# A change to a kernel

A Trainium2 kernel in Tile. Each change is traced through the code before it is run; then its result is given, and at the end why.

## The inputs

From the reference program:

~~~python
D_MODEL = 1024
BATCH = 1
SEQ = 128
DEPTH = 1
DEC_BATCH = 1
DEC_SEQ = 1024
PAST_LEN = 128
GRID_W = 64
MLA_HEADS = 8
Q_RANK = 384
KV_RANK = 256
NOPE_DIM = 64
ROPE_DIM = 32
MLA_V_DIM = 64
ROPE_BASE = 10000.0
Q_BLOCK = 128
MLA_SCALE = (NOPE_DIM + ROPE_DIM) ** -0.5
MLSTM_HEADS = 4
MLSTM_DK = 128
MLSTM_DV = 256
MLSTM_CHUNK = 64
FFN_HIDDEN = ((8 * D_MODEL // 3 + 255) // 256) * 256
EPS = 1e-6
IN_SIZES = (Q_RANK, KV_RANK, ROPE_DIM,
            MLSTM_HEADS * MLSTM_DK, MLSTM_HEADS * MLSTM_DK, MLSTM_HEADS * MLSTM_DV,
            4 * MLSTM_HEADS, MLSTM_HEADS * MLSTM_DV, 2 * D_MODEL)
N_IN = Q_RANK + KV_RANK + ROPE_DIM + 2 * MLSTM_HEADS * MLSTM_DK + 2 * MLSTM_HEADS * MLSTM_DV + 4 * MLSTM_HEADS + 2 * D_MODEL
kernel_name = "hybrid_mla_mlstm_diffusion_step"
~~~

The reference program's inputs, by name, type and shape:

~~~text
x_prompt: float32 [1, 128, 1024]
x_sample: float32 [1, 1024, 1024]
cache_ckv: float32 [1, 1, 128, 256]
cache_krope: float32 [1, 1, 128, 32]
state_C: float32 [1, 1, 2, 4, 256, 128]
state_n: float32 [1, 1, 2, 4, 128]
state_m: float32 [1, 1, 2, 4]
c: float32 [1, 1024]
c_ctx: float32 [1024]
w_mod: float32 [1, 1024, 6144]
b_mod: float32 [1, 6144]
g_norm_mix: float32 [1, 1024]
w_in: float32 [1, 1024, 5808]
b_gates: float32 [1, 16]
g_q_norm: float32 [1, 384]
w_uq: float32 [1, 384, 768]
g_kv_norm: float32 [1, 256]
w_ukv: float32 [1, 256, 1024]
g_mlstm_norm: float32 [1, 1024]
w_o_mla: float32 [1, 512, 1024]
w_o_mlstm: float32 [1, 1024, 1024]
w_out: float32 [1, 1024, 1024]
g_norm_ffn: float32 [1, 1024]
w_ffn_in: float32 [1, 1024, 5632]
w_ffn_out: float32 [1, 2816, 1024]
g_final: float32 [1024]
~~~

## The kernel

This version passes the check below. Parts that the changes do not touch are left out, as marked.

~~~python
import contextlib
import numpy as np
import concourse.bass as bass
import concourse.tile as tile
from concourse import mybir
from concourse.masks import make_identity
F32 = mybir.dt.float32
R32 = mybir.dt.float32r
I32 = mybir.dt.int32
AF = mybir.ActivationFunctionType
ALU = mybir.AluOpType
AX = mybir.AxisListType
# ... lines 13 to 19 left out
T = TP + TS
NCH = T // P
CW = 384
# ... lines 23 to 27 left out
HA = 8
# ... lines 29 to 46 left out
class K:
# ... lines 48 to 51 left out
    def nm(self, s):
        self.n += 1
        return f"{s}_{self.n}"
    def hi(self, out, in_, scale=None):
        if scale is None:
# ... lines 57 to 62 left out
    PB = {("ps1", "mm"): 6, ("ps1", "mx"): 2,
          ("ps2", "mm"): 2, ("ps2", "p1"): 4, ("ps2", "p3"): 2, ("ps3", "mx"): 3, ("ps3", "st"): 2, ("ps3", "pv"): 2, ("ps3", "mm"): 1, ("ps4", "mm"): 6, ("ps4", "m6"): 2}
    def bank(self, pool, tag):
        return pool.tile([P, 512], F32, name=self.nm(tag), tag=tag, bufs=self.PB[(pool.name, tag)])
    def load_w(self, src, kt, w, bufs=None):
        nc = self.nc
        n = kt * w
        raw = self.wp.tile([P, n], F32, name=self.nm("wr"), tag="wr", bufs=self.wb[0])
        nc.sync.dma_start(raw, src)
        h = self.wp.tile([P, n], R32, name=self.nm("wh"), tag="wo", bufs=self.wb[1])
        l = self.wp.tile([P, n], R32, name=self.nm("wl"), tag="wo", bufs=self.wb[1])
        self.hi(h, raw)
        self.lo(l, raw, h)
        return (h.rearrange("p (k f) -> p k f", k=kt), l.rearrange("p (k f) -> p k f", k=kt))
    def mm3(self, out, lhs, rhs, first, last):
        mm = self.nc.tensor.matmul
        mm(out, lhs[0], rhs[0], start=first, stop=False)
        mm(out, lhs[0], rhs[1], start=False, stop=False)
        self.pe = mm(out, lhs[1], rhs[0], start=False, stop=last).ins
    def gemm_tile(self, w, x, evac, pool, tag, chunks=CHUNKS, m=P, f0=0):
        kt = len(x)
        for ci, (c0, cw) in enumerate(chunks):
            ps = self.bank(pool, tag)
# ... lines 86 to 101 left out
    def rsqrt(self, ssq, width, n, pool):
# ... lines 103 to 108 left out
        for _ in range(3):
# ... lines 110 to 113 left out
    def row_rstd(self, rbc, acc, n, pool, pp, tag, chunks=CHUNKS):
        nc = self.nc
        for c0, cw in chunks:
            nt = -(-cw // P)
            at = [min(i * P, cw - P) for i in range(nt)]
            st = self.bank(pp, tag)
            for i in range(nt):
                nc.tensor.matmul(st[:, i:i + 1], acc[:, c0 + at[i]:c0 + at[i] + P], self.ones[:, 0:1],
                                 start=True, stop=True)
            r = pool.tile([P, nt], F32, name=self.nm("r"), tag="rs_o")
            self.rstd(r, st[:, :nt], nt, n, pool)
# ... lines 125 to 127 left out
            bc = self.bank(pp, tag)
# ... lines 129 to 140 left out
    def modulate(self, raw, t, sc, sh, k):
        nc = self.nc
        nc.vector.tensor_scalar(raw[:, :TP], t[:, :TP], sc[:, k, 0:1], sh[:, k, 0:1], op0=ALU.mult, op1=ALU.add)
        nc.vector.tensor_scalar(raw[:, TP:], t[:, TP:], sc[:, k, 1:2], sh[:, k, 1:2], op0=ALU.mult, op1=ALU.add)
# ... lines 145 to 171 left out
    def dram(self):
# ... lines 173 to 181 left out
        self.d_qn = t([HA * NOPE, T], F32, name="d_qn")
        self.d_qr = t([HA * ROPE, T], F32, name="d_qr")
        self.d_ko = t([HA * NOPE, NK], F32, name="d_ko")
        self.d_vo = t([HA, P, NCH + 1, AV], F32, name="d_vo")
# ... lines 186 to 191 left out
    def wstream(self, specs, ahead=2, prime=False):
        raws = []
        def load(i):
            src, kt, w = specs[i]
            raw = self.wp.tile([P, kt * w], F32, name=self.nm("wr"), tag="wr", bufs=self.wb[0])
            self.nc.sync.dma_start(raw, src)
            raws.append(raw)
# ... lines 199 to 202 left out
        for i, (_, kt, w) in enumerate(specs):
# ... lines 204 to 210 left out
    def tick(self, n=1):
        while n and self.q:
            try:
                next(self.q[0])
# ... lines 215 to 224 left out
    def rows(self, rbc, acc, n, pool, pp, tag):
# ... lines 226 to 229 left out
        st = self.bank(pp, tag)
        for i in range(nt):
            nc.tensor.matmul(st[:, i:i + 1], acc[:, at[i]:at[i] + P], self.ones[:, 0:1], start=True, stop=True)
        r = pool.tile([P, nt], F32, name=self.nm("r"), tag="rs_o")
        self.rstd(r, st[:, :nt], nt, n, pool)
        yield
        for b in range(0, nt, 2):
# ... lines 237 to 241 left out
            bc = self.bank(pp, tag)
# ... lines 243 to 251 left out
    def inputs(self):
        es = contextlib.ExitStack
        rb, ps, mm = es(), es(), es()
        self.q = []
        self.stores = []
        self.arB = rb.enter_context(self.pool("arB", side="right"))
# ... lines 258 to 263 left out
        pp = self.pp = ps.enter_context(self.tc.tile_pool(name="ps1", bufs=1, space=PSUM, reuse_waits="tile"))
# ... lines 265 to 268 left out
        self.sp = mm.enter_context(self.pool("u"))
        self.mp = mm.enter_context(self.pool("m"))
# ... lines 271 to 288 left out
        self.z2(mm)
    def start(self, vp):
        nc, a, pp = self.nc, self.a, self.pp
# ... lines 292 to 308 left out
        def gemv(b, q, w):
            if q == 0:
                gb[b] = self.bank(pp, "mx")[0:2]
            for k in range(2):
                nc.tensor.matmul(gb[b], self.silc[:, 2 * q + k, :], w[:, k], start=q + k == 0, stop=q + k == 4)
        def params(b):
# ... lines 315 to 317 left out
            pm = self.bank(pp, "mx")[:, 0:8].rearrange("p (f j) -> p f j", j=2)
# ... lines 319 to 335 left out
        for _ in self.rows(rbc, acc, D, sp, pp, "mm"):
            pass
# ... lines 338 to 341 left out
        loadv = lambda h, j: wv.__setitem__((h, j), next(vws))
# ... lines 343 to 379 left out
        def vmm(h, c, k):
            if k == 0:
                ps[c] = self.bank(pp, "mm")
# ... lines 383 to 408 left out
        for h in range(HM):
            for grp in (GA, GB):
                for k in range(KD):
                    if h == 0 and grp is GA and k < 4:
# ... lines 413 to 415 left out
                    if grp is GB and k in (3, 7) and h + 1 < HM:
                        loadv(h + 1, k // 4)
                    if h and grp is GA:
# ... lines 419 to 452 left out
    def z_lat(self, x):
# ... lines 454 to 456 left out
        def lat_pair(names, ws, sq, acc):
            def dst(g):
# ... lines 459 to 461 left out
                return [R[nm][:, col(j, g)] for nm, _ in names for j in range(2)]
            def done(g):
                for nm, _ in names:
# ... lines 465 to 479 left out
    def norm(self, zs, acc, off, row):
        nc = self.nc
        yield from self.rows(acc, acc, len(zs) * P, self.sp, self.pp, "mx")
# ... lines 483 to 489 left out
    def z_qk(self, h, x):
        nc, a, pp = self.nc, self.a, self.pp
# ... lines 492 to 497 left out
        def rest():
            q, k = t
            nc.sync.dma_start(self.d_q[:, :, h, :].rearrange("c p t -> p c t"), q.rearrange("p (c t) -> p c t", c=NCH))
            for n, (c0, cw) in enumerate(CHUNKS):
                m = cw // P
                sb = self.bank(pp, "mx")
                tb = self.bank(pp, "mx")
# ... lines 505 to 509 left out
                st = self.M(4 if (h + n) % 2 else 2, [P, 2, CW], "sst")
                for j, src in enumerate((sb, tb)):
                    nc.scalar.activation(st[:, j], src[:, :cw], AF.Copy, scale=KSCALE)
                    nc.sync.dma_start(self.d_s[c0 // P:c0 // P + m, :, j, h * P:(h + 1) * P].rearrange("c p t -> p c t"),
                                      st[:, j].rearrange("p (c t) -> p c t", c=m))
# ... lines 515 to 586 left out
    def gates(self):
        nc, a, o, pp = self.nc, self.a, self.o, self.pp
        V, S = nc.vector, nc.scalar
        M = self.M(4, [P, T], "g")
# ... lines 591 to 595 left out
        I, F, A, U, L, Z, N, E = (g() for _ in range(8))
# ... lines 597 to 622 left out
        for r, st, _ in dirs:
            V.tensor_tensor_scan(A[r][:, ::st], self.ones[r], F[r][:, ::st], 0.0, op0=ALU.mult, op1=ALU.add)
        yield
        V.scalar_tensor_tensor(I, I, bi, A, op0=ALU.add, op1=ALU.subtract)
        for r, st, _ in dirs:
            V.tensor_tensor_scan(F[r][:, ::st], Z[r], I[r][:, ::st], NEG, op0=ALU.add, op1=ALU.max)
        nc.gpsimd.memset(GB, 0.0)
        for r, _, e in dirs:
# ... lines 631 to 636 left out
        ps = self.bank(pp, "mx")
# ... lines 638 to 648 left out
        ps = self.bank(pp, "mx")
# ... lines 650 to 661 left out
        for r, _, e in dirs:
# ... lines 663 to 668 left out
        tp = self.bank(pp, "mx")
# ... lines 670 to 672 left out
        db = self.bank(pp, "mx")
        nc.tensor.matmul(db[:, 0:NR], self.ones[0:NR], Z[:, 0:NR], start=True, stop=True)
        S.copy(self.dec, db[:, 0:NR])
    def lat_kv(self):
        self.ckv = []
        raw = []
        for f, (sh, sl) in enumerate(((3, 5), (2, 4))):
            h, l = self.M(sh, [P, T], "lh", R32), self.M(sl, [P, T], "ll", R32)
            self.ckv.append((h, l))
            for c0, cw in CHUNKS:
                raw.append((f, slice(c0, c0 + cw)))
        ld = []
        for n in range(len(raw) + 2):
            if n < len(raw):
                w = self.bp.tile([P, CW], F32, name=self.nm("wl"), tag="sr" if n % 2 else "mj")
                self.nc.sync.dma_start(w, self.d_lat[raw[n][0]][:, raw[n][1]])
                ld.append(w)
            if n >= 2:
                (h, l), c, w = self.ckv[raw[n - 2][0]], raw[n - 2][1], ld[n - 2]
# ... lines 692 to 694 left out
    def stage(self):
        if self.half is None:
            self.sn = 1 - self.sn
            self.half = self.M(self.sn, [P, 2, GT], "st")
# ... lines 699 to 702 left out
    def proj(self):
# ... lines 704 to 709 left out
        w = next(ws)
        cc, cch, ccl = (self.sp.tile([P, 2, P], dt, name=n, tag="u2", bufs=self.ub)
                        for n, dt in (("cc", F32), ("cch", R32), ("ccl", R32)))
        nc.sync.dma_start(cc, a["c_ckv"])
        self.hi(cch, cc)
        self.lo(ccl, cc, cch)
        cckv = [(cch[:, k], ccl[:, k]) for k in range(2)]
        ckv = self.ckv
        for p in range(4):
            t = None
            def put(ps, c0, cw):
                nc.scalar.copy(t[:, c0 % GT:c0 % GT + cw], ps[:, :cw])
            for i, ch in enumerate(self.HC):
                if i % 2 == 0:
                    t = self.stage()
                self.gemm_tile(w, ckv, put, *self.fps, chunks=[ch])
                if i % 2:
                    self.store(self.d_ko[p * P:(p + 1) * P, ch[0] - HT:ch[0] + HT], t)
                if i == 1:
                    wn = next(ws)
                yield
            t = self.sp.tile([P, TP], F32, name=self.nm("kc"), tag="u2", bufs=self.ub)
            self.gemm_tile(w, cckv, put, *self.fps, chunks=[(0, P)])
            self.store(self.d_ko[p * P:(p + 1) * P, T:], t)
            w = wn
            yield
        for g in range(2):
            for i in range(NCH + 1):
                x, c = (ckv, i * P) if i < NCH else (cckv, 0)
                ps = self.bank(*self.fps)
                for k in range(2):
                    self.mm3(ps[:, :256], (x[k][0][:, c:c + P], x[k][1][:, c:c + P]), (w[0][:, k, :], w[1][:, k, :]),
                             k == 0, k == 1)
                if i % 2 == 0:
                    v = self.stage()[:, 0:4 * P].rearrange("p (h c v) -> p h c v", h=4, c=2)
                nc.scalar.copy(v[:, :, i % 2], ps[:, :256].rearrange("p (h v) -> p h v", h=4))
                if i % 2:
                    self.store(self.d_vo[4 * g:4 * g + 4, :, i - 1:i + 1, :].rearrange("h p c v -> p h c v"), v)
                if i == 4:
                    wn = next(ws)
                yield
            w = wn
        for b in range(2):
            zq = []
            for f in range(3):
                t = self.M(2 + f, [P, 2, GT], "zq", R32)
                zq.append((t[:, 0], t[:, 1]))
                for j in range(2):
                    zr = self.sp.tile([P, HT], F32, name=self.nm("zr"), tag="u2", bufs=self.ub)
                    nc.sync.dma_start(zr, self.d_lat[2 + f][:, b * GT + j * HT:b * GT + (j + 1) * HT])
                    c = slice(j * HT, (j + 1) * HT)
                    self.hi(t[:, 0, c], zr)
                    self.lo(t[:, 1, c], zr, t[:, 0, c])
            cs = self.M(5, [P, 2, GT], "cs")
            nc.sync.dma_start(cs, a["ropeq"][:, :, b * GT:(b + 1) * GT])
            def evac(ps, c0, cw):
                nc.scalar.activation(t[:, c0:c0 + cw], ps[:, :cw], AF.Copy, scale=SCALE)
            for p in range(4):
                t = self.stage()
                for i, ch in enumerate(self.HC[:2]):
                    self.gemm_tile(w, zq, evac, *self.fps, chunks=[ch])
                    if i == 0:
                        wn = next(ws)
                    yield
                self.store(self.d_qn[p * P:(p + 1) * P, b * GT:(b + 1) * GT], t)
                w = wn
            for p in range(2):
                t = self.stage()
                for i, (c0, cw) in enumerate(self.HC[:2]):
                    r = [self.sp.tile([P, HT], F32, name=self.nm("rp"), tag="u2", bufs=self.ub) for _ in range(2)]
                    for e in range(2):
                        self.gemm_tile(w, zq, lambda ps, c0, cw: nc.vector.tensor_mul(r[e], ps[:, :cw], cs[:, e, c0:c0 + cw]),
                                       *self.fps, chunks=[(c0, cw)], f0=e * P)
                        if e == 0 and i == 0:
                            wn = next(ws, None)
                        yield
                    nc.gpsimd.tensor_tensor(t[:, c0:c0 + cw], r[0], r[1], op=ALU.add)
                self.store(self.d_qr[p * P:(p + 1) * P, b * GT:(b + 1) * GT], t)
                w = wn
    def fill(self, n=1):
        with self.tc.issue_after(self.pe):
# ... lines 791 to 798 stand in the diff
        with self.pool("ml", side="right") as mp, self.tc.tile_pool(name="ps2", bufs=1, space=PSUM, reuse_waits="tile") as pp:
            self.fps = (pp, "mm")
            self.neg = mp.tile([P, 2, P], F32, name="neg")
            nc.sync.dma_start(self.neg, a["neg"])
            steps = [(d, 0, False, d == 1) for d in range(2)]
            for t in range(8):
                steps.append((0, 1 + t, True, t >= 4))
                steps.append((1, 8 - t, True, t >= 4))
            n = len(steps)
            ld, fr, po = {}, {}, {}
            self.hb, self.Vt = {}, {}
            C = None
            for i in range(-3, n + 1):
                def load(i=i):
                    if i + 3 < n:
                        ld[i + 3] = self.mload(i + 3, *steps[i + 3], mp)
                    self.flush(2)
                if i < 0:
                    load()
                if i == -2:
                    self.fill(self.FILL[0])
                if i == n - self.END:
                    self.fill(99)
                    self.flush()
# ... lines 823 to 830 stand in the diff
                if 0 <= i + 1 < n:
                    work, fr[i + 1] = self.mfront(*steps[i + 1], *ld.pop(i + 1))
                    side.append(work)
                if i - 1 >= 0 and po[i - 1]:
                    side.append(self.mpost(steps[i - 1][1], *po.pop(i - 1), mp, pp))
                if i == -1:
                    C = mp.tile([P, 8, VW], F32, name="C")
                    nc.sync.dma_start(C, a["st_C"])
                if 0 <= i < n:
                    po[i] = self.mback(*steps[i], *fr.pop(i), C, mp, pp, side, load)
                for w in side:
                    for _ in w:
                        pass
            self.flush()
    def mload(self, i, d, c, carried, second, mp):
        nc = self.nc
        eng = nc.gpsimd if i < 1 else nc.sync
        N = mp.tile([P, HM, P], F32, name=self.nm("N"), tag="N", bufs=4)
        eng.dma_start(N, self.d_nm[0, d, :, c].partition_broadcast(P))
        S = mp.tile([P, 2, HM * P], F32, name=self.nm("S"), tag="S", bufs=4)
        eng.dma_start(S, self.d_s[c])
        Q = W = None
        if c not in self.Vt:
            V = self.Vt[c] = mp.tile([P, HM, VW], F32, name=f"V{c}")
            nc.gpsimd.memset(V[:, :, DV:VW], 1.0)
            eng.dma_start(V[:, :, 0:DV], self.d_v[c])
        if carried:
            Q = mp.tile([P, HM, P], F32, name=self.nm("Q"), tag="Q", bufs=4)
            eng.dma_start(Q, self.d_q[c])
            W = self.wp.tile([P, HM, P], F32, name=self.nm("W"), tag="ws", bufs=3)
            eng.dma_start(W, self.d_nm[1, d, :, c].partition_broadcast(P))
        return S, N, Q, W
    def mfront(self, d, c, carried, second, S, E, Q, W):
        nc = self.nc
        G = nc.gpsimd
        r = 64 * d + c
        h4 = lambda t: t.rearrange("p (h t) -> p h t", h=HM)
        last = c == (NCH - 1 if d == 0 else 1)
        K = None if last else h4(S[:, 1])
        def work():
            G.tensor_tensor(E, E, self.neg[:, d:d + 1, :].broadcast_to([P, HM, P]), op=ALU.add)
            if carried:
                G.tensor_tensor(Q, Q, W, op=ALU.mult)
            yield
            for h in range(HM):
                nc.scalar.activation(E[:, h], E[:, h], AF.Exp, bias=self.tok[:, 2, r + 9 * h:r + 9 * h + 1])
            if not last:
                G.tensor_tensor(K, K, self.tok[:, 1, r:r + 28:9].unsqueeze(2).broadcast_to([P, HM, P]), op=ALU.mult)
            yield
            nc.vector.tensor_mul(E, E, h4(S[:, 0]))
        return work(), (E, Q, K)
    def mback(self, d, c, carried, second, A, Q, K, C, mp, pp, side, load):
        nc = self.nc
        r0 = 64 * d + c
        if second:
            out = self.hb[c]
        else:
            out = self.hb[c] = mp.tile([P, HM, DV], F32, name=self.nm("h"), tag="h", bufs=8)
        V = self.Vt[c]
        ssq = mp.tile([P, HM], F32, name=self.nm("ssq"), tag="ssq", bufs=2)
        den = mp.tile([P, HM, 1], F32, name=self.nm("den"), tag="den", bufs=2)
        Co = None if carried else mp.tile([P, HM, VW], F32, name=self.nm("Co"), tag="Co", bufs=2)
        mm = nc.tensor.matmul
        for h in range(HM):
            r = 4 * d + h
            if h % 2 == 0:
                pd = pp.tile([P, 2, 512], F32, name=self.nm("p1"), tag="p1", bufs=2)
            p1 = pd[:, h % 2, :VW]
            self.pe = mm(p1, A[:, h], V[:, h], start=True, stop=not carried).ins
            if carried:
                mm(p1, Q[:, h], C[:, r], start=False, stop=True)
            if K is not None:
                p3 = self.bank(pp, "p3")[:, :VW]
                self.pe = mm(p3, K[:, h], V[:, h], start=True, stop=True).ins
                if carried:
                    nc.vector.scalar_tensor_tensor(C[:, r], C[:, r], self.dec[:, r0 + 9 * h:r0 + 9 * h + 1], p3,
                                                   op0=ALU.mult, op1=ALU.add)
                else:
                    nc.scalar.copy(Co[:, h], p3)
            self.fill(self.FILL[1 + h])
            if h == 0:
                load()
            for w in side:
                next(w, None)
            if h % 2 == 1:
                dn, dh = pd[:, :, DV], den[:, h - 1:h + 1, 0]
                nc.vector.scalar_tensor_tensor(dh, dn, -1.0, self.tok[:, 0, r0 + 9 * h - 9:r0 + 9 * h + 1:9], op0=ALU.mult, op1=ALU.max)
                nc.vector.tensor_tensor(dh, dn, dh, op=ALU.max)
                nc.vector.reciprocal(dh, dh)
                for i in (h - 1, h):
                    if second:
                        nc.vector.scalar_tensor_tensor(out[:, i], pd[:, i % 2, 0:DV], den[:, i], out[:, i], op0=ALU.mult, op1=ALU.add)
                    else:
                        nc.scalar.activation(out[:, i], pd[:, i % 2, 0:DV], AF.Copy, scale=den[:, i])
        if not carried:
            self.store(self.o["C"][d], Co)
        return (out, ssq) if second else None
    def mpost(self, c, out, ssq, mp, pp):
        nc = self.nc
        sgs = []
        for g in range(2):
            sgs.append(mp.tile([P, 4, P], F32, name=self.nm("sg"), tag="sg", bufs=4))
            nc.sync.dma_start(sgs[g], self.d_z[4 * g:4 * g + 4, :, c * P:(c + 1) * P].rearrange("f p t -> p f t"))
        for h in range(HM):
            s = mp.tile([P, DV], F32, name=self.nm("hsq"), tag="hsq")
            nc.scalar.activation(s, out[:, h], AF.Square, accum_out=ssq[:, h:h + 1])
        yield
        r = self.rsqrt(ssq, HM, DV, mp)
        yield
        for h in range(HM):
            nc.scalar.activation(out[:, h], out[:, h], AF.Copy, scale=r[:, h:h + 1])
        yield
        for g in range(2):
            tp = self.bank(pp, "mm")
            for i in range(4):
                f = 4 * g + i
                nc.tensor.transpose(tp[:, i * P:(i + 1) * P], out[:, f // 2, (f % 2) * P:(f % 2 + 1) * P], self.ident)
            sl = slice(4 * g, 4 * g + 4)
            sg = sgs[g]
            nc.vector.tensor_mul(sg, sg, tp.rearrange("p (f t) -> p f t", f=4))
            self.store(self.d_hm[sl, :, c * P:(c + 1) * P].rearrange("f p t -> p f t"), sg)
            yield
    def operands(self, pool):
        q = pool.tile([QK + 1, 2, T], R32, name=self.nm("q"))
        k = pool.tile([QK + 1, 2, NK], R32, name=self.nm("k"))
        v = pool.tile([P, NCH + 1, P], R32, name=self.nm("v"))
        self.nc.gpsimd.dma_start(k[QK:], self.a["row"])
        self.nc.gpsimd.dma_start(q[QK:, 1], self.a["row"][:, 1, 0:T])
        return q, k, v
    def head_load(self, h):
        G, hp = self.nc.sync if h else self.nc.gpsimd, self.hp
        q = hp.tile([QK, T], F32, name=self.nm("rq"), tag="rq")
        k = hp.tile([QK, NK], F32, name=self.nm("rk"), tag="rk")
        v = self.wp.tile([P, NCH + 1, AV], F32, name=self.nm("rv"), tag="wr", bufs=self.wb[0])
        G.dma_start(q[0:64], self.d_qn[h * 64:(h + 1) * 64])
        G.dma_start(q[64:96], self.d_qr[h * 32:(h + 1) * 32])
        G.dma_start(k[0:64], self.d_ko[h * 64:(h + 1) * 64])
        G.dma_start(k[64:96, 0:T], self.d_kpe)
        G.dma_start(k[64:96, T:], self.a["c_kr"])
        G.dma_start(v, self.d_vo[h])
        return q, k, v
    def head_split(self, h, raw):
        q, k, v = self.sets[h % 2]
        rq, rk, rv = raw
        for o, r, n in ((q, rq, T // 3), (k, rk, NK // 4)):
            for c in range(0, r.shape[-1], n):
                s = slice(c, c + n)
                self.hi(o[0:QK, 0, s], r[:, s])
                self.lo(o[0:QK, 1, s], r[:, s], o[0:QK, 0, s])
                yield 1
        self.hi(v[:, :, 0:AV], rv)
        self.lo(v[:, :, AV:], rv, v[:, :, 0:AV])
        yield 1
    SLOTS = 5
    LAG = 2
    def attention(self):
        tc, nc, a = self.tc, self.nc, self.a
        with tc.tile_pool(name="at", bufs=1, reuse_waits="tile") as ap, \
                tc.tile_pool(name="ps3", bufs=1, space=PSUM, reuse_waits="tile") as pp:
            self.ap, self.pp = ap, pp
            self.sets.append(self.operands(ap))
            self.onr = ap.tile([P, AV], R32, name="onr")
            self.hi(self.onr, self.ones[:, 0:AV])
            self.sel = ap.tile([P, 3 * P], R32, name="selr")
            for i, x in enumerate((0.0, 1.0, 0.0)):
# ... lines 996 to 1009 stand in the diff
                        self.raw = self.head_load(h + 1)
                        side.append(self.head_split(h + 1, self.raw))
                nxt = self.maxima(*units[i + 1]) if i + 1 < len(units) else iter(())
                U = self.unit(h, b)
                for c in range(U["nc"]):
                    self.scores(U, c)
                    late.append((U, c))
                    for _ in range(2 if U["nc"] > 1 else 9):
                        next(nxt, None)
                    while len(late) > self.LAG:
                        self.values(*late.pop(0))
# ... lines 1021 to 1030 stand in the diff
                        if next(side[0], 0) == 0:
                            side.pop(0)
                    if n > N0:
                        p += NOM / (NS - N0)
                        while p >= 1:
                            p -= 1
                            with tc.issue_after(self.pe):
                                next(self.om, None)
                for _ in nxt:
                    pass
            for x in late:
                self.values(*x)
            for g in self.post:
                for _ in g:
                    pass
            for _ in self.om:
                pass
    def hm_load(self):
        raw = []
        for k in range(KD + 1):
            if k < KD:
                raw.append(self.hp.tile([P, T], F32, name=self.nm("rh"), tag=("rq", "rk")[k % 2]))
                self.nc.sync.dma_start(raw[k], self.d_hm[k])
            if k == 0:
                yield 1
            else:
                t = self.ap.tile([P, 2, T], R32, name=f"hm{k}")
                for j in range(2):
                    s = slice(j * GT, (j + 1) * GT)
                    self.hi(t[:, 0, s], raw[k - 1][:, s])
                    self.lo(t[:, 1, s], raw[k - 1][:, s], t[:, 0, s])
                self.hm.append((t[:, 0], t[:, 1]))
                yield 1
    def o_mlstm(self):
        nc = self.nc
        ws = self.wstream([(self.a["w_om"][f], KD, P) for f in range(KD)], 2, prime=True)
        next(ws)
        yield
        for f in range(KD):
            w = next(ws)
            for c0, cw in CHUNKS:
                ps = self.bank(self.pp, "mm")
                for k in range(KD):
                    x = self.hm[k]
                    self.mm3(ps[:, :cw], (w[0][:, k], w[1][:, k]), (x[0][:, c0:c0 + cw], x[1][:, c0:c0 + cw]), k == 0, k == KD - 1)
                    if k % 2 and k < KD - 1:
                        yield
                z = self.ap.tile([P, CW], F32, name=self.nm("t2"), tag="t2", bufs=1)
                nc.scalar.copy(z[:, :cw], ps[:, :cw])
                nc.sync.dma_start(self.d_t2[f, :, c0:c0 + cw], z[:, :cw])
                yield
    def maxima(self, h, b):
        nc, pp = self.nc, self.pp
        q, k, _ = self.sets[h % 2]
        if b is None:
            q0, nt, k0, kc, nk = 0, 1, 0, P, 1
        else:
            q0, nt, k0, kc, nk = TP + 256 * b, 2, TP, CW, 3
        sm = self.ap.tile([P, 8], F32, name=self.nm("sm"), tag="sm", bufs=3)
        mr = self.ap.tile([P, 2], R32, name=self.nm("mr"), tag="mr", bufs=3)
        for t in range(nt):
            for j in range(nk):
                s = self.bank(pp, "mx")
                nc.tensor.matmul(s[:, :kc], q[0:QK, 0, q0 + t * P:q0 + (t + 1) * P], k[0:QK, 0, k0 + j * kc:k0 + (j + 1) * kc],
                                 start=True, stop=True)
                nc.vector.tensor_reduce(sm[:, 3 * t + j:3 * t + j + 1], s[:, :kc], axis=AX.X, op=ALU.max, negate=True)
                yield
            if nk > 1:
                nc.vector.tensor_reduce(mr[:, t:t + 1], sm[:, 3 * t:3 * t + 3], axis=AX.X, op=ALU.min)
            else:
                nc.vector.tensor_copy(mr[:, 0:1], sm[:, 0:1])
        r = self.bank(pp, "mx")
        for t in range(nt):
            nc.tensor.matmul(r[0:1, 0:256], mr[:, t:t + 1], self.sel[:, P - t * P:3 * P - t * P], start=t == 0, stop=t == nt - 1)
        nc.scalar.copy(q[QK:, 0, q0:q0 + nt * P], r[0:1, 0:nt * P])
        yield
    def unit(self, h, b):
        if b is None:
            return dict(h=h, q0=0, n=P, kb=[0], nc=1, P={})
        return dict(h=h, q0=TP + 256 * b, n=256, kb=list(range(1, NCH + 1)), nc=self.SLOTS, P={})
    def scores(self, U, c):
        nc, ap = self.nc, self.ap
        q, k, _ = self.sets[U["h"] % 2]
# ... lines 1114 to 1116 left out
        st = self.bank(self.pp, "st").rearrange("p (m q) -> p m q", m=2)
        for e, i in enumerate(kb):
            ks = slice(i * P, (i + 1) * P)
            self.mm3(st[:, e, :n], (k[:, 0, ks], k[:, 1, ks]), (q[:, 0, qs], q[:, 1, qs]), True, True)
        p = self.wp.tile([P, 2, 256], F32, name=self.nm("p"), tag="ws", bufs=3)
        nc.scalar.activation(p[:, :m, :n], st[:, :m, :n], AF.Exp)
# ... lines 1123 to 1141 left out
    def values(self, U, c):
# ... lines 1143 to 1145 left out
        if c == 0:
            U["pv"] = self.bank(self.pp, "pv")
        pv = U["pv"]
        ph, pl = U["P"].pop(c)
        for e, i in enumerate(kb[2 * c:2 * c + 2]):
            nc.tensor.matmul(pv[:, :n], v[:, i], ph[:, e, :n], start=c + e == 0, stop=False)
            self.pe = nc.tensor.matmul(pv[:, :n], v[:, i], pl[:, e, :n], start=False, stop=i == kb[-1]).ins
# ... lines 1153 to 1155 left out
    def output(self, U):
        nc, ap = self.nc, self.ap
        h, n, pv = U["h"], U["n"], U["pv"]
        nt = n // P
        yield 1
        for t in range(nt):
            nc.tensor.matmul(pv[:, 256 + t:257 + t], U["sum"][:, 0, t * P:(t + 1) * P], self.ones[:, 0:1], start=True, stop=True)
        rd = ap.tile([P, 2], F32, name=self.nm("rd"), tag="rd", bufs=2)
        nc.vector.reciprocal(rd[:, :nt], pv[:, 256:256 + nt])
# ... lines 1165 to 1173 left out
        for e in range(2):
            nc.tensor.matmul(pv[0:AV, 256:256 + n], self.onr[:, 0:AV], dg[:, e, :nt].rearrange("p t q -> p (t q)"),
                             start=e == 0, stop=e == 1)
        t2 = ap.tile([AV, 256], F32, name=self.nm("av"), tag="av", bufs=2)
        nc.scalar.copy(t2[:, :n], pv[AV:, :n])
        nc.vector.tensor_add(t2[:, :n], t2[:, :n], pv[0:AV, :n])
        nc.vector.tensor_mul(t2[:, :n], t2[:, :n], pv[0:AV, 256:256 + n])
# ... lines 1181 to 1185 left out
    def take(self, shape, name, dt=R32, pool=None):
        i = next(i for i, s in enumerate(self.slots) if pool is None or s[0].name == pool)
# ... lines 1188 to 1193 left out
    def merge(self):
# ... lines 1195 to 1197 left out
        pp = self.pp = es.enter_context(tc.tile_pool(name="ps4", bufs=1, space=PSUM, reuse_waits="tile"))
# ... lines 1199 to 1201 left out
        yp = es.enter_context(pool("y", side="right"))
        self.slots = [(yp, f"y{i}") for i in range(16)]
        halves = [(i * HT, HT) for i in range(4)]
        y = [[self.take([P, 2, GT], "y") for _ in range(KD)] for g in range(2)]
        with pool("ma") as ap:
# ... lines 1207 to 1211 left out
            for f in range(KD):
# ... lines 1213 to 1226 left out
                self.gemm_tile(w, att, evac, pp, "mm", chunks=halves)
        ar = es.enter_context(pool("ar"))
        self.sp = es.enter_context(pool("st"))
# ... lines 1230 to 1233 left out
        raw = self.w_out(0, y[0])
        h2 = self.h2_ops(0, *raw)
        raw = self.w_out(1, y[1])
        self.h2 = [h2, self.h2_ops(1, *raw)]
    def w_out(self, g, y):
        nc, a, sp = self.nc, self.a, self.sp
        blk = [[self.take([P, 4, HT], "x1", F32) for _ in range(2)] for _ in range(2)]
        acc = sp.tile([P, GT], F32, name=self.nm("acc"), tag="uu", bufs=3)
        ops = [(y[k][0][:, 0], y[k][0][:, 1]) for k in range(KD)]
        for f in range(KD):
# ... lines 1244 to 1251 left out
            self.gemm_tile(w, ops, evac, self.pp, "mm", chunks=[(0, HT), (HT, HT)])
# ... lines 1253 to 1334 left out
    def pair(self, src, x, groups, dst, done, free=None, mid=None, tick=0):
# ... lines 1336 to 1344 left out
        for i, w in enumerate(self.w_ops(*r)):
# ... lines 1346 to 1348 left out
            for g in groups:
                h, l = x(nm, g)
                b = self.bank(self.pp, "mm")[:, :HT]
# ... lines 1352 to 1392 left out
    def ffn(self):
        nc, a, sp, pp = self.nc, self.a, self.sp, self.pp
# ... lines 1395 to 1399 left out
        for c0, cw in CHUNKS:
# ... lines 1401 to 1415 left out
            for f in range(KD):
# ... lines 1417 to 1420 left out
                ps = self.bank(pp, "mm")
# ... lines 1422 to 1444 left out
def layout(inp):
# ... lines 1446 to 1486 left out
    uq = g["w_uq"][0].reshape(QR, HA, QK)
    d["w_uqn"] = tiles(uq[:, :, :NOPE].reshape(QR, HA * NOPE))
    d["w_uqr"] = tiles(np.concatenate([uq[:, :, NOPE:].reshape(QR, 2, P), uq[:, :, NOPE + swap].reshape(QR, 2, P)], 2)
                       .reshape(QR, 512), 256)
    ukv = g["w_ukv"][0].reshape(KVR, HA, NOPE + AV)
    d["w_uk"] = tiles(ukv[:, :, :NOPE].reshape(KVR, HA * NOPE))
    d["w_uv"] = tiles(ukv[:, :, NOPE:].reshape(KVR, HA * AV), 256)
# ... lines 1494 to 1540 left out
~~~

## The check

Each version is built for the chip and then run in the instruction-level simulator with its race detector on. The run must end, and the outputs must be finite and agree with the reference within bounds. A version can fail by a data race, a semaphore race, a deadlock, NaN or inf, wrong values, a read of memory that it has not written, or a refusal by the build. The simulator fills memory that was never written with NaN and refuses most reads of bytes that still belong to an earlier tile. Tile gives a tile its slot at its first write; tiles of one tag take their slots in the order in which the code first writes them, while other ready work may be reordered; a deadlock over slots is found when the kernel is built.

## Change 1, to the kernel above

~~~diff
--- before.py
+++ after.py
@@ -791,8 +791,8 @@
             for _ in range(n):
                 next(self.big, None)
         self.flush(2)
-    FILL = (20, 1, 1, 0, 1)
-    END = 2
+    FILL = (24, 1, 1, 0, 1)
+    END = 4
     def z2(self, mm):
         tc, nc, a = self.tc, self.nc, self.a
         self.big = self.proj()
@@ -823,8 +823,8 @@
                     mm.close()
                     self.h0 = contextlib.ExitStack()
                     self.hp = self.h0.enter_context(self.pool("h0"))
+                    self.raw = self.head_load(0)
                     self.sets = [self.operands(self.hp)]
-                    self.raw = self.head_load(0)
                     self.om = self.o_mlstm()
                     next(self.om)
                 side = [self.head_split(0, self.raw)] if i == n - 1 else []
@@ -996,14 +996,15 @@
                 self.hi(self.sel[:, i * P:(i + 1) * P], self.ident, x)
             self.hm = []
             hml = self.hm_load()
-            next(hml)
+            for tag in ("mm", "pv", "st", "mx"):
+                self.bank(pp, tag)
             side = []
             units = [(h, b) for h in range(HA) for b in (0, 1, 2, 3, None)]
             for _ in self.maxima(*units[0]):
                 pass
             late, self.post = [], []
             n = p = 0
-            NS, N0, NOM = HA * (4 * self.SLOTS + 1), 13, 86
+            NS, N0, NOM = HA * (4 * self.SLOTS + 1), 15, 86
             for i, (h, b) in enumerate(units):
                 if b == 0 and h + 1 < HA:
                     if h:
@@ -1021,10 +1022,10 @@
                     if self.post and next(self.post[0], 0) == 0:
                         self.post.pop(0)
                     n += 1
-                    if i < 2:
-                        if n < 9:
+                    if i < 3:
+                        if n >= 4 and n < 13:
                             next(hml, None)
-                        if n == 9:
+                        if n == 13:
                             self.raw = self.head_load(1)
                             side.append(self.head_split(1, self.raw))
                     elif side:
~~~

### Trace

1. The diff, hunk by hunk.
   - `FILL[0]` goes from 20 to 24 and `END` from 2 to 4. This moves the trips of `proj` and the step at which pools `u` and `m` close and `h0` opens.
   - `self.raw = self.head_load(0)` moves ahead of `self.operands(self.hp)`. It touches tags `rq`, `rk`, `wr`, the DRAM tensors `d_qn`, `d_qr`, `d_ko`, `d_kpe`, `d_vo` and the input `c_kr`.
   - The early `next(hml)` goes. One tile per tag `mm`, `pv`, `st`, `mx` of `ps3` is requested and dropped. `N0` goes from 13 to 15.
   - In the unit loop `i < 2` becomes `i < 3`, the `hml` window becomes n = 4..12, and head 1's load and split are queued at n = 13.

2. Does `proj` still finish before its pools close? The row layout gives T = 1152 (`halves` has four pieces of HT, so HT = 288), and `HC` has four entries. Its yields are 4·(4+1) = 20 for keys, 2·10 = 20 for values and 2·(8+8) = 32 for queries, 72 in all. Before, 20 + 16·3 = 68 were taken by step 16. Now 24 + 14·3 = 66 are taken by step 14. `self.fill(99)` takes the last 6, and `self.flush()` issues the pending stores before `mm.close()`. Later `fill` calls meet `next(self.big, None)` on a finished generator. The bodies of `store` and `flush` are left out, so no bound on pending stores is derived here. The four extra trips are the value loop's i = 0..3, which take their weights from the `w` already in hand.

3. With n = 18, steps 14..17 now run after `u` and `m` are gone. Does any of them use those pools? `mload` takes `mp` and `self.wp`; `mfront` allocates nothing; `mback` uses `mp` and `pp`; `mpost` is passed `mp`, `pp`. Each `mp` there is the pool `ml`, opened with `side="right"`. New tags in `ml` after step 14: `V{c}` is complete when chunk 8 and chunks 1..7 have been loaded, by the steps of t = 3, and `sg`, `hsq` first appear with the steps of t = 4, from step 11 on. So `ml` adds no tag once `h0` is open.

4. `head_load(0)` before `operands`: `self.hp` is assigned on the line above, and the DRAM reads follow `self.flush()`. The `wr` order stays `rv` first, then the primed weights of `o_mlstm`. In code order the six loads on the Pool queue now precede the `row` loads; four of them wait on `proj` stores and one on the earlier store of `d_kpe`, whose producers were all issued earlier, so nothing they wait for stands behind them. That closes.

5. The four dropped bank tiles: none is written, and a tile takes its slot at its first write, so none holds a slot. The bank total is `mx` 3 + `st` 2 + `pv` 2 + `mm` 1 = 8, which is the eight 2 KiB banks per partition the Trainium skill gives for PSUM.

6. Does `hm_load` still complete? It makes KD + 1 = 9 trips. Before: one early plus n = 1..8. Now: n = 4..12, nine calls. Units 0, 1, 2 have `nc` = `SLOTS` = 5, so n is 1..5, 6..10 and 11..15; all of n = 4..13 lies in `i < 3`. `next(self.om, None)` starts only at `n > N0` with N0 = 15, after all eight entries of `self.hm` exist. `head_load(1)` at n = 13 requests `rq` and `rk` after the last `hm` split has been issued. That part holds.

7. Is head 1's split finished before its first reader? `head_split` yields 3 times for q (steps of T // 3 = 384), 4 times for k (steps of NK // 4 = 320, NK = 1280) and once for v: 8 trips. It is advanced only under `elif side:`, one `next(side[0], 0)` per chunk, and only when `i < 3` is false. It is queued at n = 13. At n = 14 and 15 the branch `i < 3` is taken and neither inner test holds, so nothing advances. Unit 3 covers n = 16..20: five trips.
   - Trips 1..3 write q columns 0:384, 384:768 and 768:1152.
   - Trips 4 and 5 write k columns 0:320 and 320:640.
   - k 640:960, k 960:1280 and v are still to come.

8. Who reads first? At i = 4, which is `(0, None)`, `nxt = self.maxima(*units[i + 1])` is for `(1, 0)`, with `q, k, _ = self.sets[1]`. That unit has `nc` = 1, so `for _ in range(2 if U["nc"] > 1 else 9): next(nxt, None)` calls it nine times, ahead of the side branch of the same trip. `maxima` has 2·3 + 1 = 7 yields, so it runs to its end there. Its matmuls read `k[0:QK, 0, k0 + j * kc:k0 + (j + 1) * kc]` with k0 = 128, kc = 384:
   - j = 0 reads 128:512, written.
   - j = 1 reads 512:896, of which 640:896 is unwritten.
   - j = 2 reads 896:1280, all unwritten.

9. Could something else have filled those bytes? `self.sets.append(self.operands(ap))` makes this k fresh in pool `at`, and `operands` writes only `k[QK:]`, the single extra row. Rows 0..95 come from `head_split` alone. Head 1 is the first user of `sets[1]`. No loop drains `side` between unit 3 and unit 4 in the printed lines. Dependencies follow the order of the code, so the later split becomes a write after this read and cannot supply it.

10. The former schedule checks the count: `i < 2` let the side run at n = 11..20, ten trips for eight needed, so all of k was ready before n = 21. The change leaves five.

11. Ranking: the pool move, the load order, the bank requests and the `hml` window raised no failure. The read in step 8 is certain on every schedule, since it is fixed by code order. The first fault expected is `maxima(1, 0)` with j = 1 reading k columns 640 and up of head 1, bytes this tile has not written: never-written NaN, or bytes still belonging to an earlier tile. The forecast is a refused or unwritten read.

Verdict before the run: it reads memory that it has not written, or goes out of bounds (chance of passing: 3 in 100).

### Result

The version read memory that it had not written, or went out of bounds.

~~~text
RuntimeError: Attempt to read data for sbuf tensor k_1514_9159 (id: 979) accessed memory that's potentially conflicting with
  - N_1323_8271 (line 848, 
~~~

## Trying a fix

Steps 7 to 9 found this: k_1514_9159 is head 1's fresh k. N_1323_8271, line 848, is an earlier `mload` tile on its unwritten bytes; the message is cut there. Seven split trips must precede n = 21. Opening `elif side:` from n = 14 supplies them, keeping the new load window.

~~~diff
--- before.py
+++ after.py
@@ -1023,5 +1023,5 @@
                         self.post.pop(0)
                     n += 1
-                    if i < 3:
+                    if n < 14:
                         if n >= 4 and n < 13:
                             next(hml, None)
~~~

Trips n = 14..20 now write the three q pieces and four k pieces, so `maxima(1, 0)` finds all 1280 columns written. The v piece follows at n = 21, before head 1's first `values`. The nine `hml` calls and the load at n = 13 are unchanged, and no tile or slot is added. The remaining risk is a fault that this read hid, such as in the later use of tags `wr`, `rq` or `rk`. Chance of passing: 91 in 100.

The patched version passed the check.

The pass confirms that trips n = 14..20, opened by `if n < 14:`, write all of q and k before `maxima(1, 0)` reads them; the patched version was not run on a chip. The patch cures the fault; of the change it gives up only the gate `i < 3`, whose effect past n = 13 was the two idle trips n = 14 and 15. Seven trips meet seven needed pieces, so `maxima` has no spare one. The v piece comes at n = 21, before head 1's first `values`.

## Why change 1 failed

The rule comes from the code and the message: a tile's columns must be written, in code order, before a matmul such as those of `maxima` reads them. Before the change the side branch ran from n = 11, ahead of the look-ahead `maxima`, and that early start was the only protection.

A chip would be exposed too: the matmuls would take stale bytes as keys and the row maximum could come from them. How far the outputs would move was not run.

The trace in hindsight. The forecast was right. Steps 7 and 8 decided it. Recounted, 72 yields of `proj`, nine `hm_load` calls, ten trips formerly and seven yields in `maxima` all hold. One detail of step 3 is false: `steps` begins with `(d, 0, False, d == 1)`, so step 1 already has `second` true and `mpost`, with `sg` and `hsq`, first runs at i = 2, not from step 11 on. Its conclusion, that `ml` adds no tag once `h0` is open, still stands. The result settles step 11's doubt between NaN and an earlier tile's bytes: the bytes belonged to an `N` tile. Step 2 left the bodies of `store` and `flush` open because they are not printed; the verdict did not rest on them. The moved load, the earlier pool close, the bank requests, the later `hml` window and the load at n = 13 all stay in the patched version, which passed the check.

To carry over. When a change delays or gates a generator that writes an operand piece by piece, count the trips it gets before the first reader, including a look-ahead reader such as `maxima` of the next unit, against the trips it needs.
